# A change to a kernel

A Trainium2 kernel in Tile. Each change is traced through the code before it is run; then its result is given, and at the end why.

## The inputs

From the reference program:

~~~python
D_MODEL = 1024
BATCH = 1
SEQ = 2048
DEPTH = 1
DEC_BATCH = 1
DEC_SEQ = 64
PAST_LEN = 2048
CHUNK = 64
HEAD_DIM = 64
SSM_WIDTH = D_MODEL // 2
SSM_HEADS = SSM_WIDTH // HEAD_DIM
SSM_GROUPS = 2
D_STATE = 128
CONV_W = 4
CONV_DIM = SSM_WIDTH + 2 * SSM_GROUPS * D_STATE
ATTN_WIDTH = D_MODEL - SSM_WIDTH
ATTN_HEADS = ATTN_WIDTH // HEAD_DIM
KV_HEADS = 2
Q_PER_KV = ATTN_HEADS // KV_HEADS
WINDOW = 128
WIN_CHUNKS = WINDOW // CHUNK
D_FF = 256 * math.ceil(8 * D_MODEL / (3 * 256))
IN_COLS = SSM_WIDTH + CONV_DIM + SSM_HEADS + ATTN_WIDTH + 2 * KV_HEADS * HEAD_DIM
V_COL_START = IN_COLS - KV_HEADS * HEAD_DIM
LN_EPS = 1e-5
RMS_EPS = 1e-5
DEEPNORM_ALPHA = (2.0 * DEPTH) ** 0.25
DEEPNORM_BETA = (8.0 * DEPTH) ** -0.25
kernel_name = 'hymba_ssd_swa_sink_alibi_deepnorm_stream_step'
~~~

The reference program's inputs, by name, type and shape:

~~~text
x_prompt: float32 [1, 2048, 1024]
x_sample: float32 [1, 64, 1024]
state_conv: float32 [1, 1, 3, 1024]
state_ssm: float32 [1, 1, 8, 64, 128]
cache_k: float32 [1, 1, 128, 2, 64]
cache_v: float32 [1, 1, 128, 2, 64]
w_in: float32 [1, 1024, 2312]
conv_w: float32 [1, 4, 1024]
conv_b: float32 [1, 1024]
dt_bias: float32 [1, 8]
a_log: float32 [1, 8]
d_skip: float32 [1, 8]
ssm_norm_w: float32 [1, 512]
attn_sinks: float32 [1, 8]
w_out: float32 [1, 1024, 1024]
ln1_g: float32 [1, 1024]
ln1_b: float32 [1, 1024]
w_gate: float32 [1, 1024, 2816]
w_up: float32 [1, 1024, 2816]
w_down: float32 [1, 2816, 1024]
ln2_g: float32 [1, 1024]
ln2_b: float32 [1, 1024]
~~~

## The kernel

This version passes the check below. Parts that the changes do not touch are left out, as marked.

~~~python
import math
from contextlib import ExitStack
from itertools import zip_longest
import concourse.bass as bass
import concourse.tile as tile
from concourse import mybir
from concourse.bass_isa import ReduceOp
from concourse.masks import make_identity
from concourse._compat import with_exitstack
F16 = mybir.dt.float16
BF16 = mybir.dt.bfloat16
F32 = mybir.dt.float32
U32 = mybir.dt.uint32
I32 = mybir.dt.int32
AF = mybir.ActivationFunctionType
ALU = mybir.AluOpType
AX = mybir.AxisListType
PSUM = bass.MemoryType.PSUM
DRAM = bass.MemoryType.DRAM
P = 128
D = 1024
KC = D // P
SEQ = 2048
DSEQ = 64
BLK = 256
NB = SEQ // BLK
DFF = 2816
NF = DFF // P
NP_ = NF // 2
NH = 8
XB = 8
HI = {}
LO = {}
AT = (4,6,7,8)
ALPHA = 2.0 ** 0.25
LN_EPS = 1e-5
RMS_EPS = 1e-5
COL_X, COL_B, COL_C, COL_DT, COL_Q, COL_K = 512, 1024, 1280, 1536, 1544, 2056
VO = 128
DTO = 256
KVW = 264
BK, BV, BQ, BX, BB, BC, BZ = 8, 8, 4, 2, 6, 7, 0
TP = 1.0 / 3.0
@with_exitstack
def layer_kernel(ctx: ExitStack, tc: tile.TileContext, I, O, consts):
    nc = tc.nc
    V, S, G, T, Q = nc.vector, nc.scalar, nc.gpsimd, nc.tensor, nc.sync
    cp = ctx.enter_context(tc.tile_pool(name="cp", bufs=1))
    small = ctx.enter_context(tc.tile_pool(name="small", bufs=4))
    es_w = ExitStack()
    ap_ = es_w.enter_context(tc.tile_pool(name="apool", bufs=9, side="right"))
    dp = ctx.enter_context(tc.tile_pool(name="dp", bufs=1, space=DRAM))
    psm = ctx.enter_context(tc.tile_pool(name="psm", bufs=2, space=PSUM))
    xp = I["x_prompt"].rearrange("b l d -> (b l) d")
    xs = I["x_sample"].rearrange("b l d -> (b l) d")
    def pool(name, stack, **kw):
        return stack.enter_context(tc.tile_pool(name=name, reuse_waits="tile", **kw))
    def bc_ap(ap1d, n):
        return bass.AP(tensor=ap1d.tensor, offset=ap1d.offset, ap=[[0, P], [1, n]])
    def scale_from(amax, inv, s, top=2.0 ** 13, tag="", ps=None):
        pm = small.tile([P, 1], F32, tag="pm" + tag, name="pm")
        if ps is None:
            G.partition_all_reduce(pm, amax, P, ReduceOp.absmax)
        else:
            T.matmul(ps, amax.to_broadcast([P, P]), ident, start=True, stop=True)
            V.tensor_reduce(out=pm, in_=ps, op=ALU.max, axis=AX.X)
        scale_bits(pm, inv, s, top, tag)
    def max3():
        return psx[0].tile([P, P], F32, tag="max", name="pmx")
    psx = []
    def scale_bits(pm, inv, s, top=2.0 ** 13, tag=""):
        pb = small.tile([P, 1], F32, tag="pb" + tag, name="pb")
        V.tensor_scalar(out=pb.bitcast(U32), in0=pm.bitcast(U32), scalar1=0x7F000000, scalar2=0x7F000000,
                        op0=ALU.bitwise_and, op1=ALU.bitwise_xor)
        V.tensor_scalar(out=s, in0=pb, scalar1=2.0 ** 60, scalar2=top, op0=ALU.min, op1=ALU.mult)
        V.reciprocal(inv, s)
    def absmax(out, in_):
        ax = {2: AX.X, 3: AX.XY, 4: AX.XYZ}[len(in_.shape)]
        V.tensor_reduce(out=out, in_=in_, op=ALU.max, axis=ax, apply_absolute_value=True)
    def rsqrt(v, y, n, L=P, tag="rsw"):
        w = small.tile([P, 4], F32, tag=tag, name="rsw")[:L, :n]
        V.tensor_scalar(out=y.bitcast(I32), in0=v.bitcast(I32), scalar1=1, scalar2=None,
                        op0=ALU.arith_shift_right)
        V.tensor_scalar(out=y.bitcast(I32), in0=y.bitcast(I32), scalar1=-1, scalar2=0x5F3759DF,
                        op0=ALU.mult, op1=ALU.add)
        for _ in range(3):
            V.tensor_tensor(out=w, in0=y, in1=y, op=ALU.mult)
            V.scalar_tensor_tensor(out=w, in0=w, scalar=-0.5, in1=v, op0=ALU.mult, op1=ALU.mult)
            V.scalar_tensor_tensor(out=y, in0=w, scalar=1.5, in1=y, op0=ALU.add, op1=ALU.mult)
    def rsqrt1(v, eps, y, L=P):
        w = small.tile([P, 1], F32, tag="rsw1", name="rsw1")[:L]
        V.tensor_scalar(out=v, in0=v, scalar1=eps, scalar2=0.5, op0=ALU.add, op1=ALU.mult)
        V.tensor_scalar(out=y.bitcast(I32), in0=v.bitcast(I32), scalar1=1, scalar2=None,
                        op0=ALU.arith_shift_right)
        V.tensor_scalar(out=y.bitcast(I32), in0=y.bitcast(I32), scalar1=-1, scalar2=0x5EF759DF - 2 ** 31,
                        op0=ALU.mult, op1=ALU.add)
        for _ in range(3):
            V.scalar_tensor_tensor(out=w, in0=y, scalar=v, in1=y, op0=ALU.mult, op1=ALU.mult)
            V.scalar_tensor_tensor(out=y, in0=w, scalar=-1.5, in1=y, op0=ALU.add, op1=ALU.mult)
    def mm3(out, lh, ll, rh, rl, start=True, stop=True, resume=False):
        kw = {"skip_group_check": True} if resume else {}
        T.matmul(out, lh, rh, start=start, stop=False, **kw)
        T.matmul(out, lh, rl, start=False, stop=False, **kw)
        T.matmul(out, ll, rh, start=False, stop=stop, **kw)
    es_a, es_e = ExitStack(), ExitStack()
    ea = pool("ea", es_a, bufs=1, side="right")
    def load_x(src, r0, n, b):
        L = min(n, P)
        ts_ = []
        for t in range((n + P - 1) // P):
            if n < P:
                xt = [ea.tile([P, 512], F32, tag="tmp", bufs=4, name=f"x{b}_{t}_{kk}") for kk in range(2)]
                for kk in range(2):
                    Q.dma_start(out=xt[kk][:L], in_=src[r0:r0 + L, kk * 512:kk * 512 + 512])
            else:
                x_ = ea.tile([P, D], F32, tag="x", bufs=2, name=f"x{b}_{t}")
# ... lines 117 to 120 left out
    def scale_x(ts_, n, ps=None):
        L = min(n, P)
        am = small.tile([P, 2], F32, tag="xam", name="xam")
# ... lines 124 to 130 left out
        am1 = small.tile([P, 1], F32, tag="am", name="am1")
        V.tensor_tensor(out=am1, in0=am[:, 0:1], in1=am[:, 1:2], op=ALU.max)
        xinv = small.tile([P, 2], F32, tag="xinv", name="xinv")
        scale_from(am1, xinv[:, 0:1], xinv[:, 1:2], tag="x", ps=ps)
        return ts_, xinv
    def split_x(ts_, xinv, n, b, parts=False, ps=None):
        L = min(n, P)
        w = min(n, BLK)
        xs_ = [[ea.tile([P, 4, w], F16, tag=f"xh{w}", bufs=XB if w == BLK else 4, name=f"x{b}_{hl}_{kk}")
                for kk in range(2)] for hl in range(2)]
        def part(t, kk):
                xt = ts_[t]
                pt = (ps or psm).tile([P, 4, P], F32, tag="sm" if ps else "mm", name="ptx")
                for k in range(4):
                    T.transpose(pt[:, k, :L], xt[kk][:L, k * P:k * P + P], ident[:L, :L])
                h = xs_[0][kk][:, :, t * P:t * P + L]
                lo = xs_[1][kk][:, :, t * P:t * P + L]
                S.activation(h, pt[:, :, :L], AF.Identity, scale=xinv[:, 1:2])
                V.scalar_tensor_tensor(out=lo, in0=pt[:, :, :L], scalar=xinv[:, 1:2], in1=h,
                                       op0=ALU.mult, op1=ALU.subtract)
# ... lines 151 to 158 left out
    def fetch_w(i, rawp):
        raw = rawp.tile([P, KC, KVW], F32, tag="raw", name=f"raw{i}")
# ... lines 161 to 181 left out
    ident = cp.tile([P, P], F32, name="ident")
    make_identity(nc, ident)
    invw = cp.tile([P, 9], F32, name="invw")
    wsc = cp.tile([P, 9], F32, name="wsc")
    ones = cp.tile([P, 1], F32, name="ones")
    G.memset(ones, 1.0)
    nd = [dp.tile([P, 2, D], F32, name=f"nd{b}", tag=f"nd{b}") for b in range(NB + 1)]
    hd = [[dp.tile([P, 2, 4, P], F16, name=f"hd{b}_{i}", tag=f"hd{b}_{i}") for i in range(8)] for b in range(NB)]
    hds = dp.tile([P, 2, 2, 4, DSEQ], F16, name="hds", tag="hds")
    wsd = [[[dp.tile([P, 2, 4, P], F16, name=f"ws{p}_{m}_{i}", tag=f"ws{p}_{m}_{i}") for i in range(8)]
            for m in range(2)] for p in range(NP_)]
    mix = [dp.tile([P, 2, 2, 2, 4, P] if b < NB else [P, 2, 1, 2, 4, DSEQ], F16, name=f"mix{b}", tag=f"mix{b}")
# ... lines 194 to 198 left out
    def load_w(i, raw):
        w = 256 if i < 8 else KVW
        am = small.tile([P, 1], F32, tag="am", name="am")
        wt = ap_.tile([P, 2, KC, KVW], F16, tag="A", name=f"w{i}")
# ... lines 203 to 219 left out
    ixs = [cp.tile([P, 9], F32, name=f"ix{i}") for i in range(2)]
    xh0 = [split_x(*x_first[0], DSEQ, NB, ps=pss)]
    def first_w(i, raw):
        wA[i] = load_w(i, raw)
        if i == 8:
            xh0.append(split_x(*x_first[1], BLK, 0, ps=pss))
        for j in range(2):
            V.tensor_tensor(out=ixs[j][:, i:i + 1], in0=invw[:, i:i + 1], in1=x_first[j][1][:, 0:1], op=ALU.mult)
    first_w(8, raw8)
    first_w(6, raw6)
    vc = e1.tile([P, P], F32, tag="v", bufs=5, name="vc")
    Q.dma_start(out=vc, in_=I["cache_v"].rearrange("o b t g d -> (o b t) (g d)"))
    vmc = small.tile([P, 1], F32, tag="vmx", bufs=8, name="vmc")
    absmax(vmc, vc)
    ss = ea.tile([P, 4, P], F32, tag="tmp", bufs=4, name="ss")
    Q.dma_start(out=ss, in_=I["state_ssm"].rearrange("o b (j h) p n -> (o b h p) j n", h=2))
    first_w(7, fetch_w(7, rawp))
    triu = e1.tile([P, P], F32, name="triu")
    Q.dma_start(out=triu, in_=consts["triu"])
    abias = e1.tile([P, 4, 192], F32, name="abias")
    sel = cp.tile([P, NH], BF16, name="sel")
# ... lines 241 to 244 left out
    par = cp.tile([P, 84], F32, name="par")
    dts_b = cp.tile([P, NH], F32, name="dtb")
    a_neg = cp.tile([P, NH], F32, name="a_neg")
    dcol = cp.tile([P, 4], F32, name="dcol")
    sink = cp.tile([P, 4], F32, name="sink")
    invm = cp.tile([P, 9], F32, name="invm")
    hsc = cp.tile([P, 2], F32, name="hsc")
    eps = cp.tile([P, 1], F32, name="eps")
    G.memset(eps, 1.0)
    CW = lambda i, c: par[:, i * 8 + c:i * 8 + c + 1]
    CB = lambda c: par[:, 32 + c:33 + c]
    NW = lambda c: par[:, 40 + c:41 + c]
    G1 = par[:, 44:52]
    B1 = par[:, 52:60]
    with tc.tile_pool(name="ld", bufs=1) as ld:
        rows = ld.tile([P, P], F32, name="rows")
# ... lines 261 to 266 left out
        pp = psc.tile([P, P], F32, tag="at", name="pp")
# ... lines 268 to 270 left out
        hv = ld.tile([P, 4, NH], F32, name="hv")
# ... lines 272 to 281 left out
        gm = ld.tile([P, 2], F32, name="gm")
        absmax(gm[:, 0:1], G1)
        absmax(gm[:, 1:2], B1)
        gm2 = ld.tile([P, 2], F32, name="gm2")
        G.partition_all_reduce(gm2, gm, P, ReduceOp.absmax)
        hb = ld.tile([P, 1], F32, name="hb")
# ... lines 288 to 292 left out
    if True:
        def proj_pair(i, xh, n, cols=(0, 1)):
            w = wA[i]
            ps = psm.tile([P, 2, 256], F32, tag="mm", name=f"mm{i}")
            for c in cols:
                for k in range(KC):
                    mm3(ps[:, c, :n], w[:, 0, k, c * P:c * P + P], w[:, 1, k, c * P:c * P + P],
                        xh(0, k, 0, n), xh(1, k, 0, n), start=(k == 0), stop=(k == KC - 1))
            return ps
        def softplus_da(dtr, n, dt, dA):
            sh = [P, 2, NH]
            na = small.tile(sh, F32, tag="sp1", name="na")[:, :n]
            V.scalar_tensor_tensor(out=na, in0=dtr, scalar=-1.0, in1=dtr, op0=ALU.mult, op1=ALU.min)
            u = small.tile(sh, F32, tag="sp2", name="u")[:, :n]
            S.activation(u, na, AF.Exp)
            r = small.tile(sh, F32, tag="sp3", name="r")[:, :n]
            V.tensor_scalar(out=r, in0=u, scalar1=2.0, scalar2=None, op0=ALU.add)
            V.reciprocal(r, r)
            s_ = small.tile(sh, F32, tag="sp4", name="s_")[:, :n]
            V.tensor_tensor(out=s_, in0=u, in1=r, op=ALU.mult)
            t = small.tile(sh, F32, tag="sp5", name="t")[:, :n]
            V.tensor_tensor(out=t, in0=s_, in1=s_, op=ALU.mult)
            q = small.tile(sh, F32, tag="sp6", name="q")[:, :n]
# ... lines 316 to 321 left out
        def in_proj(b, st, xh, ixw):
            sample = b == NB
            n = DSEQ if sample else BLK
            L = min(n, P)
# ... lines 326 to 329 left out
            kT = e1.tile([P, P + BLK], F32, tag="kT", bufs=2, name=f"kT{b}")
            if not sample and b > 0:
                G.tensor_copy(kT[:, :P], st["prev"]["kT"][:, BLK:BLK + P])
            if sample:
                kc_ = e1.tile([P, P], F32, tag="v", bufs=5, name="kc_")
                Q.dma_start(out=kc_[:, :P], in_=I["cache_k"].rearrange("o b t g d -> (o b t) (g d)"))
                pk = psc.tile([P, 512], F32, tag="at", name="pk")
# ... lines 337 to 339 left out
            psv = psm.tile([P, 512], F32, tag="mm", name="psv").rearrange("p (t c) -> p t c", t=2)
# ... lines 341 to 344 left out
            dtr = small.tile([P, 2, NH], F32, tag="dtr", name="dtr")
            for t in range(nt):
# ... lines 347 to 350 left out
                v = e1.tile([P, P], F32, tag="v", bufs=5, name=f"v{b}_{t}")
# ... lines 352 to 355 left out
                vmx = small.tile([P, 1], F32, tag="vmx", bufs=8, name="vmx")
# ... lines 357 to 360 left out
            dt = small.tile([P, 2, NH], F32, tag="dt", name="dt")
            dA = small.tile([P, 2, NH], F32, tag="dA", name="dA")
# ... lines 363 to 366 left out
            bm_ = small.tile([P, 1], F32, tag="bm", name="bm")
# ... lines 368 to 371 left out
            msc = small.tile([P, 1], F32, tag="msc", name="msc")
            if sample or b == 0:
                scale_from(bm_, invm[:, b:b + 1], msc, tag="m")
            xT = e1.tile([P, 4, BLK], F32, tag="xT", bufs=2, name=f"xT{b}")
            bcT = e1.tile([P, 4, BLK], F32, tag="bcT", bufs=2, name=f"bcT{b}")
            hist = small.tile([P, 3, 8], F32, tag="hist", bufs=3, name=f"hist{b}")
            for i, (wi, dst, c2) in enumerate(((6, bcT, 0), (7, bcT, 2), (2, xT, 0), (3, xT, 2))):
# ... lines 379 to 381 left out
                cin = ea.tile([P, 2, BLK + 3], F32, tag="cin", bufs=4, name=f"cin{b}_{i}")
# ... lines 383 to 385 left out
                cc = ea.tile([P, 2, BLK], F32, tag="tmp", bufs=4, name="cc")[:, :, :n]
# ... lines 387 to 391 left out
                th = ea.tile([P, 2, BLK], F32, tag="tmp", bufs=4, name="th")[:, :, :n]
# ... lines 393 to 395 left out
            zs = e1.tile([P, 4, BLK], F32, tag="zs", bufs=2, name=f"zs{b}")
            for i in range(2):
                yield
                ps = proj_pair(i, xh, n)
                zt = ea.tile([P, 2, BLK], F32, tag="tmp", bufs=4, name="zt")[:, :, :n]
                th = ea.tile([P, 2, BLK], F32, tag="tmp", bufs=4, name="zth")[:, :, :n]
# ... lines 402 to 406 left out
            for i in range(2):
                yield
                ps = proj_pair(4 + i, xh, n)
                q = e1.tile([P, 4, 2, 64], F32, tag="q", bufs=4, name=f"q{b}_{i}")
# ... lines 411 to 415 left out
        def mixers(st, Sst):
            b, n = st["b"], st["n"]
            L, nt = st["L"], st["nt"]
            for t in range(nt):
                my = eb.tile([P, 2, 4, L], F16, tag="my", bufs=4, name=f"my{b}_{t}")
                late = (st["bm"], b) if t == 0 and not st["sample"] and b else None
                Sst = ssd_tile(t, L, st["xT"], st["bcT"], st["zs"], st["dt"], st["dA"], Sst, my, st["msc"], late)
                Q.dma_start(out=mix[b][:, 0, t], in_=my)
            for t in range(nt):
                mo = eb.tile([P, 2, 4, L], F16, tag="mo", bufs=3, name=f"mo{b}_{t}")
# ... lines 426 to 429 left out
        def softplus_da_L(dtr, dt, dA, L):
            G.memset(dtr[:, 1], 0.0)
            G.memset(dtr[64:, 0], 0.0)
            softplus_da(dtr, 2, dt, dA)
        def ssd_tile(t, L, xT, bcT, zs, dt, dA, Sst, my, msc, late):
            tok = slice(t * P, t * P + L)
            dAt, dtt = dA[:L, t], dt[:L, t]
            pB = pss.tile([P, 512], F32, tag="sm", name="pB")
# ... lines 438 to 440 left out
            d3 = eb.tile([P, P], F32, tag="d3", bufs=1, name="d3")
# ... lines 442 to 445 left out
            c3 = eb.tile([P, P], BF16, tag="c3", bufs=1, name="c3")[:, :L]
# ... lines 447 to 450 left out
            cs = small.tile([P, NH], F32, tag="cs", name="cs")
            V.tensor_copy(cs[:L], pB[:L, 256:264])
            btok = eb.tile([P, 256], F32, tag="bt", bufs=1, name="btok")
            S.activation(btok[:L], pB[:L, :256], AF.Copy)
            te = small.tile([P, 2, NH], F32, tag="te", name="te")
            if L < P:
                G.memset(te[:, 0], 0.0)
            ex = eb.tile([P, 4, P], F32, tag="ex", bufs=1, name="ex")
            pcb = pss.tile([P, 2, 256], F32, tag="sm", name="pcb")
# ... lines 460 to 463 left out
            cbm = eb.tile([P, 2, P], F32, tag="cbm", bufs=1, name="cbm")
# ... lines 465 to 467 left out
            for g in range(2):
                cum = pss.tile([P, 4, P], F32, tag="sm", name="cum")
# ... lines 470 to 475 left out
                seg = eb.tile([P, 4, P], F32, tag="seg", bufs=3, name="seg")
# ... lines 477 to 489 left out
            px = pss.tile([P, 512], F32, tag="sm", name="px")
            for j in range(4):
                T.transpose(px[:L, j * P:j * P + P], xT[:, j, tok], ident)
            xdt = eb.tile([P, NH, 64], F32, tag="xdt", bufs=1, name="xdt")
            V.tensor_tensor(out=xdt[:L], in0=px[:L].rearrange("p (h d) -> p h d", d=64),
                            in1=dtt.unsqueeze(2).to_broadcast([L, NH, 64]), op=ALU.mult)
            xw = eb.tile([P, NH, 64], F32, tag="xw", bufs=1, name="xw")
            G.tensor_tensor(out=xw[:L], in0=xdt[:L], in1=te[:L, 0].unsqueeze(2).to_broadcast([L, NH, 64]),
                            op=ALU.mult)
            po = pss.tile([P, 4, P], F32, tag="sm", name="po")
            for j in range(4):
                T.matmul(po[:, j, :L], Sst[:, j * P:j * P + P], bcT[:, 2 + j // 2, tok], start=True, stop=True)
            y = eb.tile([P, 4, P], F32, tag="tmpb", bufs=4, name="y")
            V.tensor_tensor(out=y[:, :, :L], in0=po[:, :, :L], in1=ex[:, :, :L], op=ALU.mult)
            pd = pss.tile([P, 4, P], F32, tag="sm", name="pd")
# ... lines 505 to 511 left out
            pS = pss.tile([P, 512], F32, tag="sm", name="pS")
# ... lines 513 to 515 left out
            Sn = e1.tile([P, 512], F32, tag="S", bufs=2, name="Sn")
# ... lines 517 to 520 left out
            sq = eb.tile([P, 4, P], F32, tag="tmpb", bufs=4, name="sq")
            S.activation(sq[:, :, :L], y[:, :, :L], AF.Square)
            pn = pss.tile([P, 512], F32, tag="sm", name="pn")
# ... lines 524 to 527 left out
            vv = small.tile([P, 2], F32, tag="vv", name="vv")
            V.tensor_scalar(out=vv[:L], in0=pn[:L, 256:258], scalar1=1.0 / 256.0, scalar2=RMS_EPS,
                            op0=ALU.mult, op1=ALU.add)
            rs = small.tile([P, 2], F32, tag="rs", name="rs")
            rsqrt(vv[:L], rs[:L], 2, L)
            V.tensor_scalar(out=rs[:L], in0=rs[:L], scalar1=msc[:L], scalar2=None, op0=ALU.mult)
            pr = pss.tile([P, 2, P], F32, tag="sm", name="pr")
            for g in range(2):
                T.matmul(pr[:, g, :L], rs[:L, g:g + 1].to_broadcast([L, P]), ident[:L, :L], start=True, stop=True)
            ms = eb.tile([P, 4, P], F32, tag="tmpb", bufs=4, name="ms")
            for g in range(2):
# ... lines 539 to 543 left out
        def attn_chunk(b, ci, sample, qT, kT, vt, mo, msc):
            first = b == 0 and not sample
            nk = 192 if not first else min(192, 64 * ci + 64)
            k0 = 64 * ci + 192 - nk
            if first and ci < 2:
                segs = [(vt[1], 0, nk, 0)]
            elif ci % 2 == 0:
# ... lines 551 to 553 left out
            pv = [psc.tile([P, 2, 256], F32, tag="at", name="pscr") for g in range(2)]
# ... lines 555 to 558 left out
            scp = eb.tile([P, 832], F32, tag="sc", bufs=2, name="sc")
            sc = scp[:, 64:].rearrange("p (i k) -> p i k", i=4)
            if len(segs) == 2 and segs[0][1]:
                G.memset(scp[:, :64], 0.0)
            m = small.tile([P, 4], F32, tag="m", name="m")
# ... lines 564 to 568 left out
            nm = small.tile([P, 4], F32, tag="nm", name="nm")
            V.tensor_scalar(out=nm, in0=m, scalar1=-1.0, scalar2=None, op0=ALU.mult)
            es = small.tile([P, 4], F32, tag="es", name="es")
# ... lines 572 to 574 left out
            dn = small.tile([P, 4], F32, tag="dn", name="dn")
# ... lines 576 to 581 left out
            PT = []
            for s_, (v, r0, r1, c0) in enumerate(segs):
                ptp = psc.tile([P, 4, P], F32, tag="at", name="ptp")
                PT.append(eb.tile([P, 4, P], F32, tag="PT", bufs=3, name="PT"))
# ... lines 586 to 589 left out
            pov = psc.tile([P, 4, 64], F32, tag="at", name="pov")
# ... lines 591 to 598 left out
        def finish(st, co, so, ko, vo, sample):
            n, L = st["n"], st["L"]
            ph = pss.tile([P, 512], F32, tag="sm", name="ph")
            T.transpose(ph[:24, :P], st["hist"].rearrange("p i c -> p (i c)"), ident)
            ot = eb.tile([P, 512], F32, tag="tmpb", bufs=4, name="ot")
            V.tensor_copy(ot[:24, :P], ph[:24, :P])
            Q.dma_start(out=co.rearrange("o b i (c p) -> (o b i c) p", p=P), in_=ot[:24, :P])
            pS = pss.tile([P, 512], F32, tag="sm", name="pSo")
            for j in range(4):
                T.transpose(pS[:, j * P:j * P + P], st["S"][:, j * P:j * P + P], ident)
            ot2 = eb.tile([P, 4, P], F32, tag="tmpb", bufs=4, name="ot2")
# ... lines 610 to 613 left out
            pk = pss.tile([P, 512], F32, tag="sm", name="pko")
            T.transpose(pk[:, :P], st["kT"][:, n:n + P], ident)
            ot3 = eb.tile([P, 512], F32, tag="tmpb", bufs=4, name="ot3")
# ... lines 617 to 624 left out
    zh = cp.tile([P, 3, 8], F32, name="zh")
    G.memset(zh, 0.0)
    vm0 = small.tile([P, 1], F32, tag="vmx", bufs=8, name="vm0")
    G.memset(vm0, 0.0)
    hs = par[:, 60:84].rearrange("p (i c) -> p i c", i=3)
    pS0 = psc.tile([P, 512], F32, tag="at", name="pS0")
    for j in range(4):
        T.transpose(pS0[:, j * P:j * P + P], ss[:, j], ident)
    S1 = e1.tile([P, 512], F32, tag="S", bufs=2, name="S1")
# ... lines 634 to 637 left out
    def ahead(b):
        if len(nxt) == 1:
            ts_, xinv = scale_x(nxt[0], BLK, pss.tile([P, P], F32, tag="sm", name="pxm") if b > 1 else None)
            nxt[:] = (xinv,) + split_x(ts_, xinv, BLK, b, parts=True)
# ... lines 642 to 650 left out
    S0 = e1.tile([P, 512], F32, tag="S", bufs=2, name="S0")
    G.memset(S0, 0.0)
    mixers(st, S0)
    woi = cp.tile([P, 2], F32, name="woi")
    wos = cp.tile([P, 4], F32, name="wos")
    wo = []
    def prep_wo():
        raws = []
        am8 = small.tile([P, KC], F32, tag="am8", name="am8")
        wov = I["w_out"].rearrange("o e d -> (o e) d")
        for k2 in range(4):
            raw = ap_.tile([P, 2, D], F32, tag="A", name=f"wor{k2}")
            for i in range(2):
# ... lines 664 to 670 left out
                junk = eb.tile([P, D], F16, tag="tmpb", bufs=4, name="junk")
# ... lines 672 to 674 left out
        am = small.tile([P, 1], F32, tag="am", name="amo")
        absmax(am, am8)
        scale_from(am, woi[:, 0:1], woi[:, 1:2], ps=pss.tile([P, P], F32, tag="sm", name="pwm"))
        V.tensor_scalar(out=wos, in0=par[:, 40:44], scalar1=woi[:, 1:2], scalar2=None, op0=ALU.mult)
        V.tensor_scalar(out=woi[:, 0:1], in0=woi[:, 0:1], scalar1=1.0 / ALPHA, scalar2=None, op0=ALU.mult)
        for k in range(KC):
            if k % 2 == 0:
                wt = ap_.tile([P, 2, 2, D], F16, tag="A", name=f"wo{k}")
# ... lines 683 to 696 left out
    for b in range(1, NB):
        xinv, xh, _ = nxt
        nxt = []
        ixw = small.tile([P, 9], F32, tag="ixw", name="ixw")
# ... lines 701 to 703 left out
        for i, _ in enumerate(in_proj(b, st, xh, ixw)):
            if b + 1 < NB and i == 1:
                nxt.append(load_x(xp, (b + 1) * BLK, BLK, b + 1))
            if b + 1 < NB and i in AT:
                ahead(b + 1)
                nxt[2]()
        del st["prev"]
        if b == NB - 1:
            gb1 = ap_.tile([P, 2, D], F32, tag="A", name="gb1")
# ... lines 713 to 718 left out
    def layer_norm(r, L, eps_, mu_r):
        bs = small.tile([P, 2, 6], F32, tag="bs", name="bs")
        for c in range(2):
            V.bn_stats(out=bs[:L, c], in_=r[:, c * 512:c * 512 + 512])
        ag = small.tile([P, 2], F32, tag="ag", name="ag")
        V.bn_aggr(out=ag[:L], in_=bs[:L])
        V.tensor_scalar(out=ag[:L, 1:2], in0=ag[:L, 1:2], scalar1=eps_, scalar2=None, op0=ALU.add)
        V.tensor_copy(mu_r[:L, 0:1], ag[:L, 0:1])
        rsqrt(ag[:L, 1:2], mu_r[:L, 1:2], 1, L, "rsw2")
    es_2 = ExitStack()
    p2 = pool("p2", es_2, bufs=1, side="right")
    gs_ = cp.tile([P, KC], F32, name="gs_")
    bs_ = cp.tile([P, KC], F32, name="bs_")
    V.tensor_scalar(out=gs_, in0=G1, scalar1=hsc[:, 1:2], scalar2=None, op0=ALU.mult)
    V.tensor_scalar(out=bs_, in0=B1, scalar1=hsc[:, 1:2], scalar2=None, op0=ALU.mult)
    def op_rows(b, t, iv):
        L = P if b < NB else DSEQ
        mt = [p2.tile([P, 2, 4, L], F16, tag="mt", bufs=5, name=f"mt{b}_{t}") for kk in range(2)]
        for kk in range(2):
            Q.dma_start(out=mt[kk], in_=mix[b][:, kk, t])
        r = p2.tile([P, D], F32, tag="x", bufs=4, name="x2")[:L]
        Q.dma_start(out=r, in_=(xp[b * BLK + t * P:b * BLK + t * P + L] if b < NB else xs))
        for hh in range(2):
            cs = slice(hh * 512, hh * 512 + 512)
            ps = psm.tile([P, 512], F32, tag="mm", name="pso")
# ... lines 744 to 748 left out
        mr = small.tile([P, 2], F32, tag="mr", name="mr")
        layer_norm(r, L, LN_EPS / ALPHA ** 2, mr)
        V.tensor_scalar(out=r, in0=r, scalar1=mr[:L, 0:1], scalar2=mr[:L, 1:2],
                        op0=ALU.subtract, op1=ALU.mult)
        return r
    hbs, B0, direct = {}, {}, set()
    def op_cols(b, t, r, trp, trt):
        L = P if b < NB else DSEQ
        hb = hbs.setdefault(b, {})
        for kk in range(2):
            pt = trp.tile([P, 4, P], F32, tag=trt, name="pth")
            for k in range(4):
                T.transpose(pt[:, k, :L], r[:, (4 * kk + k) * P:(4 * kk + k + 1) * P], ident[:L, :L])
            h = p2.tile([P, 4, P], F32, tag="hs", bufs=4, name="hs32")
# ... lines 763 to 770 left out
        def put(out, x, i=None):
            here = b < 4 and i in B0
            ht = B0[i][:, b] if here else p2.tile([P, 2, 4, L], F16, tag="ht", bufs=3, name=f"ht{b}")
            S.activation(ht[:, 0], x, AF.Copy)
            V.tensor_tensor(out=ht[:, 1], in0=x, in1=ht[:, 0], op=ALU.subtract)
            if here:
                direct.add((b, i))
            else:
                Q.dma_start(out=out, in_=ht)
# ... lines 780 to 795 left out
    def out_proj(blocks, trp, trt, todo=None):
        for b in blocks:
            iv = small.tile([P, 1], F32, tag="iv", name="iv")
            V.tensor_tensor(out=iv, in0=invm[:, b:b + 1], in1=woi[:, 0:1], op=ALU.mult)
            for t in range(2 if b < NB else 1):
                r = op_rows(b, t, iv)
                if todo:
                    op_cols(*todo)
                todo = (b, t, r, trp, trt)
        return todo
    EARLY = (0, 1)
# ... lines 807 to 812 left out
    ORD = (1, 6, 2, 7, 5, 4, 3)
    def b_tiles(pool_, h, order):
        return {i: pool_.tile([P, 4, 2, 4, P], F16, tag="B", bufs=len(order), name=f"B{h}_{i}") for i in order}
# ... lines 816 to 823 left out
    invs = cp.tile([P, NP_, 3], F32, name="invs")
    wts = {}
    def w_tiles(p, m, order):
        return {i: p3.tile([P, 2, 4, P], F16, tag=f"w{m}", bufs=10, name=f"w{m}_{p}_{i}") for i in order}
    def bound(raw, junk):
        am = small.tile([P, 2], F32, tag="am2", name="am2")
        for j in range(2):
            S.activation(junk, raw[:, j], AF.Abs, accum_out=am[:, j:j + 1])
        V.tensor_tensor(out=am[:, 0:1], in0=am[:, 0:1], in1=am[:, 1:2], op=ALU.max)
        return am[:, 0:1]
    def prep_w(p, m):
        raw = p3.tile([P, KC, 256], F32, tag="raw", bufs=2, name=f"raw{m}_{p}")
# ... lines 836 to 838 left out
        sc = small.tile([P, 1], F32, tag="fsc", name="fsc")
# ... lines 840 to 844 left out
        def put(i, x):
            S.activation(w[i][:, 0], x, AF.Identity, scale=sc)
            V.scalar_tensor_tensor(out=w[i][:, 1], in0=x, scalar=sc, in1=w[i][:, 0], op0=ALU.mult, op1=ALU.subtract)
            Q.dma_start(out=wsd[p][m][i], in_=w[i])
# ... lines 849 to 861 left out
    def prep_d(h, p):
        raw = p3.tile([P, 2, D], F32, tag="raw", bufs=2, name=f"rawd_{p}")
        Q.dma_start(out=raw, in_=wdv[:, p])
        w = {i: p3r.tile([P, 2, 512], F16, tag="wd", bufs=9, name=f"wd_{p}_{i}")
             for i in ((0,) + ORD if scheme(h, p) else (1, 0, 2, 3))}
        am = bound(raw, w[0].rearrange("p l d -> p (l d)"))
        sc = small.tile([P, 1], F32, tag="fsc", name="fsc")
# ... lines 869 to 872 left out
        def put(i, x):
            S.activation(w[i][:, 0], x, AF.Identity, scale=sc)
            V.scalar_tensor_tensor(out=w[i][:, 1], in0=x, scalar=sc, in1=w[i][:, 0], op0=ALU.mult, op1=ALU.subtract)
# ... lines 876 to 888 left out
    def scheme(h, p):
        return h == 1 and p < NP_ - 2
    def load_ws(p, m, order):
        wts[p, m] = w_tiles(p, m, order)
        for i in order:
            Q.dma_start(out=wts[p, m][i], in_=wsd[p][m][i])
    def get_w(h, p, m):
        if p >= NP_:
            h, p = h + 1, 0
        if h == 2:
            return
        if m == 2:
            prep_d(h, p)
        elif h == 0:
            prep_w(p, m)
        else:
            load_ws(p, m, ORD + (0,))
    sB = p3.tile([P, 2, 2, 4, DSEQ], F16, name="sB")
    Q.dma_start(out=sB, in_=hds)
    gb = {}
    def tmp():
        return p3r.tile([P, 512], F32, tag="a", bufs=10, name="a")
    class Group:
        def __init__(self, B, rows):
            self.B, self.rows, self.acts, self.h = B, rows, {}, rows[0][0][0] // 4
            self.sub = B is sB
            self.q0, self.nq = rows[0][0][0] % 4, len(rows)
            self.qs = slice(self.q0, self.q0 + self.nq)
    ACC = {1: ("a", True), 6: ("b", True), 2: ("a", False), 7: ("c", True), 5: ("d", True), 4: ("c", False),
           3: ("d", False)}
    def products_sample(w):
        ps = psp.tile([P, 2, DSEQ], F32, tag="p", name="pss")
        for f in range(2):
            for kk in range(2):
                a = w[((1, 2), (0, 4))[f][kk]]
                for k in range(4):
                    mm3(ps[:, f], a[:, 0, k], a[:, 1, k], sB[:, kk, 0, k], sB[:, kk, 1, k],
                        start=(kk + k == 0), stop=(kk == 1 and k == 3))
        return ps
    def products(w, g):
        s, B = {}, g.B
        tile4 = lambda x: x.rearrange("p (b c) -> p b c", b=4)[:, :g.nq]
        for i in ORD:
            bk, first = ACC[i]
            if first:
                s[bk] = psp.tile([P, 4, P], F32, tag="p", name="ps")[:, :g.nq]
            ps = s[bk]
            for k in range(4):
                mm3(ps, w[i][:, 0, k], w[i][:, 1, k], B[i][:, g.qs, 0, k], B[i][:, g.qs, 1, k],
                    start=first and k == 0, stop=k == 3, resume=not first)
            if i == 1:
                s["u"] = tile4(tmp())
                S.activation(s["u"], ps, AF.Copy)
            elif i == 6:
                V.tensor_tensor(out=s["u"], in0=ps, in1=s["u"], op=ALU.add)
            elif i == 7:
                s["7"] = tile4(tmp())
                S.activation(s["7"], ps, AF.Copy)
            elif i == 5:
                s["5"] = tile4(tmp())
                S.activation(s["5"], ps, AF.Copy)
                G.tensor_tensor(out=s["7"], in0=s["7"], in1=s["5"], op=ALU.add)
            elif i == 4:
                s["21"] = tile4(tmp())
                V.tensor_tensor(out=s["21"], in0=ps, in1=s["u"], op=ALU.add)
            elif i == 3:
                s["12"] = tile4(tmp())
                V.tensor_tensor(out=s["12"], in0=ps, in1=s["u"], op=ALU.add)
                V.tensor_tensor(out=s["7"], in0=s["7"], in1=s["u"], op=ALU.add)
                s["22"], s["11"] = s["7"], s["a"]
        return s
    CS = ("11", "12", "21", "22")
    def gate(p, groups):
        ig = invs[:, p, 0:1]
        for g in groups:
            if g.sub:
                ps = products_sample(wts[p, 0])
                g.sg = p3r.tile([P, 2, DSEQ], F32, tag="sgs", bufs=2, name="sgs")
                S.activation(g.sg, ps, AF.Silu, scale=ig)
                continue
            s = products(wts[p, 0], g)
            g.sg = {}
            for c in CS:
                o = s["5"] if c == "11" else s[c]
                S.activation(o, s[c], AF.Silu, scale=ig)
                g.sg[c] = o
    def up(h, p, groups):
        iu = invs[:, p, 1:2]
        for g in groups:
            am = small.tile([P, 4], F32, tag="ama", name="ama")
            if g.sub:
                o = g.sg
                V.scalar_tensor_tensor(out=o, in0=products_sample(wts[p, 1]), scalar=iu, in1=o,
                                       op0=ALU.mult, op1=ALU.mult)
                absmax(am[:, 0:1], o)
            else:
                s = products(wts[p, 1], g)
                for j, c in enumerate(CS):
                    o = s["5"] if c == "11" else s[c]
                    V.scalar_tensor_tensor(out=o, in0=s[c], scalar=iu, in1=g.sg[c], op0=ALU.mult, op1=ALU.mult)
                    absmax(am[:, j:j + 1], o)
                    s[c] = o
                absmax(am[:, 0:1], am)
            asc = small.tile([P, 1], F32, tag="asc", name="asc")
            ai = small.tile([P, 1], F32, tag="ai", bufs=8, name="ai")
            scale_from(am[:, 0:1], ai, asc, 2.0 ** 11 if scheme(h, p) and not g.sub else 2.0 ** 13,
                       ps=max3())
            act = {}
            g.acts[p] = act, ai
            def split(at, x):
                S.activation(at[:, 0], x, AF.Identity, scale=asc)
                V.scalar_tensor_tensor(out=at[:, 1], in0=x, scalar=asc, in1=at[:, 0], op0=ALU.mult, op1=ALU.subtract)
            def put(i, x):
                if g.nq == 4:
                    act[i] = p3r.tile([P, 2, 4, P], F16, tag="act", bufs=7, name="act")
                else:
                    if i % 2:
                        two[0] = p3r.tile([P, 2, 2, 2, P], F16, tag="act", bufs=7, name="act2")
                    act[i] = two[0][:, (i - 1) % 2]
                split(act[i], x)
            two = [None]
            if g.sub:
                at = p3r.tile([P, 2, 2, DSEQ], F16, tag="acts", bufs=2, name="acts")
                split(at, o)
                for f in range(2):
                    act[f] = at[:, :, f]
                continue
            a11, a12, a21, a22 = s["11"], s["21"], s["12"], s["22"]
            put(1, a11)
            if not scheme(h, p):
                put(2, a12)
                put(3, a21)
                put(4, a22)
                continue
            put(4, a22)
            G.tensor_tensor(out=a22, in0=a21, in1=a22, op=ALU.add)
            G.tensor_tensor(out=a21, in0=a11, in1=a21, op=ALU.subtract)
            G.tensor_tensor(out=a11, in0=a22, in1=a11, op=ALU.subtract)
            put(6, a11)
            put(2, a12)
            put(7, a21)
            put(5, a22)
            G.tensor_tensor(out=a12, in0=a12, in1=a11, op=ALU.subtract)
            put(3, a12)
    accs = {}
    def acc_init(b, t):
        L = P if b < NB else DSEQ
        if b < NB:
            a = accs[b, t] = p3r.tile([P, D], F32, tag="acc", bufs=8, name=f"acc{b}_{t}")
        else:
            a = accs[b, t] = p3.tile([P, 2, D], F32, tag="raw", bufs=2, name="accn")[:, 0]
        Q.dma_start(out=a[:L], in_=nd[b][:L, t])
    def norms2():
        gb[2] = p3.tile([P, 2, D], F32, tag="raw", bufs=2, name="gb")
        for j, nm in enumerate(("ln2_g", "ln2_b")):
            Q.dma_start(out=gb[2][:, j], in_=bc_ap(I[nm], D))
    def add_to(acc, cs, ps, ai):
        V.scalar_tensor_tensor(out=acc[:, cs], in0=ps, scalar=ai, in1=acc[:, cs], op0=ALU.mult, op1=ALU.add)
    HALF = (slice(0, 512), slice(512, 1024))
    def down_sample(p, g):
        (act, aw), wd = g.acts[p], wts[p, 2]
        pd = psm.tile([P, KC, DSEQ], F32, tag="mm", name="pdt")
        for c in range(KC):
            cs = slice(c % 4 * P, c % 4 * P + P)
            for f in range(2):
                w = wd[((1, 0), (2, 3))[f][c // 4]]
                mm3(pd[:, c], w[:, 0, cs], w[:, 1, cs], act[f][:, 0], act[f][:, 1], start=(f == 0), stop=(f == 1))
        if p == 0:
            accs["s"] = p3r.tile([P, KC, DSEQ], F32, name="accs")
            V.tensor_scalar(out=accs["s"], in0=pd, scalar1=aw, scalar2=None, op0=ALU.mult)
        else:
            V.scalar_tensor_tensor(out=accs["s"], in0=pd, scalar=aw, in1=accs["s"], op0=ALU.mult, op1=ALU.add)
        if p == NP_ - 1:
            acc_init(NB, 0)
            r = accs[NB, 0][:DSEQ]
            for hh in range(2):
                pt = psm.tile([P, 512], F32, tag="mm", name="pst")
                for c in range(4):
                    T.transpose(pt[:DSEQ, c * P:c * P + P], accs["s"][:, 4 * hh + c], ident)
                V.tensor_tensor(out=r[:, HALF[hh]], in0=pt[:DSEQ], in1=r[:, HALF[hh]], op=ALU.add)
    def down_rows(p, g, row, end=False):
        (act, aw), wd = g.acts[p], wts[p, 2]
        b, t = row
        for hh in range(2):
            pd = (psp.tile([P, 512], F32, tag="p", name="pds") if end else
                  psm.tile([P, 512], F32, tag="mm", name="pds"))
            for f in range(2):
                w = wd[((1, 0), (2, 3))[f][hh]]
                a = act[1 + f + 2 * t][:, :, b % 4 - g.q0]
                mm3(pd, a[:, 0], a[:, 1], w[:, 0], w[:, 1], start=(f == 0), stop=(f == 1))
            add_to(accs[row], HALF[hh], pd, aw)
    DORD = (1, 2, 7, 5, 6, 4, 3)
    DACC = {1: ("a", True), 6: ("a", False), 2: ("b", True), 7: ("c", True), 5: ("d", True), 4: ("c", False),
            3: ("d", False)}
    def down(p, g, b):
        (act, ai), wd = g.acts[p], wts[p, 2]
        r1, r2 = accs[b, 0], accs[b, 1]
        c1, c2 = HALF
        if p == 0:
            accs[b, "u"] = p3r.tile([P, 512], F32, tag="accu", bufs=4, name=f"accu{b}")
        u = accs[b, "u"]
        bank = {}
        for i in DORD:
            bk, first = DACC[i]
            if first:
                bank[bk] = (psm.tile([P, 512], F32, tag="mm", name="pd") if bk in "ab" else
                            psp.tile([P, 512], F32, tag="p", name="pd"))
            ps = bank[bk]
            mm3(ps, act[i][:, 0, b % 4], act[i][:, 1, b % 4], wd[i][:, 0], wd[i][:, 1], start=first, stop=True,
                resume=not first)
            if i == 6 and p == 0:
                S.activation(u, ps, AF.Identity, scale=ai)
            elif i == 6:
                add_to(u, slice(0, 512), ps, ai)
            else:
                r, cs = {1: (r1, c1), 2: (r1, c1), 7: (r2, c2), 5: (r2, c2), 4: (r2, c1), 3: (r1, c2)}[i]
                add_to(r, cs, ps, ai)
        if not scheme(g.h, p + 1):
            for r, cs in ((r1, c2), (r2, c1), (r2, c2)):
                G.tensor_tensor(out=r[:, cs], in0=r[:, cs], in1=u, op=ALU.add)
    def row_stats(r, L, mu, var):
        junk = p3r.tile([P, 2, 512], F16, tag="wd", bufs=9, name="junk").rearrange("p l d -> p (l d)")[:L]
        sm = small.tile([P, 2], F32, tag="sm", bufs=2, name="sm")
        S.activation(junk, r, AF.Identity, accum_out=sm[:L, 0:1])
        V.tensor_scalar(out=mu, in0=sm[:L, 0:1], scalar1=1.0 / D, scalar2=None, op0=ALU.mult)
        V.tensor_scalar(out=sm[:L, 0:1], in0=sm[:L, 0:1], scalar1=-1.0 / D, scalar2=None, op0=ALU.mult)
        S.activation(junk, r, AF.Square, bias=sm[:L, 0:1], accum_out=sm[:L, 1:2])
        V.tensor_scalar(out=var, in0=sm[:L, 1:2], scalar1=1.0 / D, scalar2=None, op0=ALU.mult)
    def last(rows, end):
        b, n = rows[0][0], len(rows)
        L = P if b < NB else DSEQ
        mv = small.tile([P, 2, 2], F32, tag="mv", bufs=2, name="mv")[:L]
        rs = small.tile([P, 2], F32, tag="mr", name="rs2")[:L, :n]
        nb = small.tile([P, 2], F32, tag="nb", name="nb")[:L, :n]
        with tc.high_priority(offset=PRI):
            for j, row in enumerate(rows):
                r = accs[row][:L]
                if end and j == 0 and b != 7:
                    row_stats(r, L, mv[:, 0, 0:1], mv[:, 0, 1:2])
                else:
                    bs = small.tile([P, 2, 6], F32, tag="bs", name="bs")
                    for c in range(2):
                        V.bn_stats(out=bs[:L, c], in_=r[:, c * 512:c * 512 + 512])
                    V.bn_aggr(out=mv[:, j], in_=bs[:L])
            for j in range(n):
                rsqrt1(mv[:, j, 1:2], LN_EPS / ALPHA ** 2, rs[:, j:j + 1], L)
                if not end:
                    V.scalar_tensor_tensor(out=nb[:, j:j + 1], in0=mv[:, j, 0:1], scalar=-1.0, in1=rs[:, j:j + 1],
                                           op0=ALU.mult, op1=ALU.mult)
        for j, row in enumerate(rows):
            r = accs[row][:L]
            if end:
                V.scalar_tensor_tensor(out=r, in0=r, scalar=mv[:, j, 0:1], in1=gb[2][:L, 0],
                                       op0=ALU.subtract, op1=ALU.mult)
                V.scalar_tensor_tensor(out=r, in0=r, scalar=rs[:, j:j + 1], in1=gb[2][:L, 1],
                                       op0=ALU.mult, op1=ALU.add)
            else:
                S.activation(r, r, AF.Identity, scale=rs[:, j:j + 1], bias=nb[:, j:j + 1])
                V.tensor_tensor(out=r, in0=r, in1=gb[2][:L, 0], op=ALU.mult)
                G.tensor_tensor(out=r, in0=r, in1=gb[2][:L, 1], op=ALU.add)
            c0 = b * BLK + j * P
            Q.dma_start(out=(O["y_p"].rearrange("b l d -> (b l) d")[c0:c0 + P] if b < NB else
                             O["y_s"].rearrange("b l d -> (b l) d")), in_=r)
    PRI = 400
    def prod(q, g, rows):
        if rows is g.rows[0]:
            ai = g.acts[q][1]
            V.tensor_tensor(out=ai, in0=ai, in1=invs[:, q, 2:3], op=ALU.mult)
        if g.sub:
            down_sample(q, g)
            return
        if q == 0:
            for row in rows:
                acc_init(*row)
        if scheme(g.h, q):
            down(q, g, rows[0][0])
            return
        for row in rows:
            down_rows(q, g, row, g.nq < 4)
    def flush(pend):
        if not pend:
            return
        p, groups = pend
        if p == NP_ - 1:
            norms2()
        for g in reversed(groups):
            for rows in g.rows:
                prod(p, g, rows)
                if p == NP_ - 1:
                    last(rows, False)
    for m in range(3):
        get_w(0, 0, m)
    pend = None
    blocks = lambda b0, b1: [[(b, 0), (b, 1)] for b in range(b0, b1)]
    for h in range(2):
        Bt = {**(b_tiles(p3, h, ORD[:5]) if h else B0), **b_tiles(p3r, h, ORD[5:])}
        for i in ORD:
            for q in range(4):
                if h or (q, i) not in direct:
                    Q.dma_start(out=Bt[i][:, q], in_=hd[4 * h + q][i])
        groups = [Group(Bt, blocks(4 * h, 4 * h + 4))]
        if h == 1:
            groups.append(Group(sB, [[(NB, 0)]]))
        for p in range(NP_ - 2 if h else NP_):
            gate(p, groups)
            flush(pend)
            get_w(h, p + 1, 0)
            if p or h:
                get_w(h, p, 2)
            up(h, p, groups)
            get_w(h, p + 1, 1)
            pend = (p, groups)
    p, p1 = NP_ - 2, NP_ - 1
    ga, gs, gb_ = Group(Bt, blocks(4, 6)), groups[1], Group(Bt, blocks(6, 8))
    gate(p, [ga, gs])
    flush(pend)
    get_w(1, p1, 0)
    get_w(1, p, 2)
    up(1, p, [ga, gs])
    get_w(1, p1, 1)
    gate(p1, [ga, gs])
    load_ws(p, 0, ORD)
    get_w(1, p1, 2)
    up(1, p1, [ga, gs])
    load_ws(p, 1, ORD)
    gate(p, [gb_])
    norms2()
    for g in (gs, ga):
        for rows in g.rows:
            prod(p, g, rows)
            prod(p1, g, rows)
    load_ws(p1, 0, ORD)
    up(1, p, [gb_])
    load_ws(p1, 1, ORD)
    for g in (gs, ga):
        for rows in g.rows:
            last(rows, True)
    gate(p1, [gb_])
    for rows in gb_.rows:
        prod(p, gb_, rows)
    up(1, p1, [gb_])
    for rows in gb_.rows:
        prod(p1, gb_, rows)
        last(rows, True)
_INS = ['x_prompt', 'x_sample', 'state_conv', 'state_ssm', 'cache_k', 'cache_v', 'w_in', 'conv_w', 'conv_b',
        'dt_bias', 'a_log', 'd_skip', 'ssm_norm_w', 'attn_sinks', 'w_out', 'ln1_g', 'ln1_b', 'w_gate', 'w_up',
        'w_down', 'ln2_g', 'ln2_b']
_OUTS = [('y_p', (1, 2048, 1024)), ('y_s', (1, 64, 1024)), ('conv_p', (1, 1, 3, 1024)),
         ('ssm_p', (1, 1, 8, 64, 128)), ('k_p', (1, 1, 128, 2, 64)), ('v_p', (1, 1, 128, 2, 64)),
         ('conv_s', (1, 1, 3, 1024)), ('ssm_s', (1, 1, 8, 64, 128)), ('k_s', (1, 1, 128, 2, 64)),
         ('v_s', (1, 1, 128, 2, 64))]
def _constants():
    import numpy as np
    triu = np.triu(np.ones((P, P), np.float32))
    q = np.arange(64)[:, None] + 128
    dist = np.abs(q - np.arange(192)[None, :]).astype(np.float32)
    abias = np.zeros((P, 4, 192), np.float32)
    for jj in range(2):
        for g in range(2):
            for hp in range(2):
                abias[64 * jj:64 * jj + 64, 2 * g + hp] = -(2.0 ** -(4 * g + 2 * hp + jj + 1)) * dist
    return {"triu": triu, "abias": abias}
def build(shapes):
    import numpy as _np
    import concourse.bacc as _bacc
    nc = _bacc.Bacc("TRN2", target_bir_lowering=False, num_devices=1, dynamic_dma_scratch_size=1024)
    I = {k: nc.dram_tensor(f"in_{k}", shapes[k], F32, kind="ExternalInput").ap() for k in _INS}
    C = {k: nc.dram_tensor(f"c_{k}", v.shape, F32, kind="ExternalInput").ap() for k, v in _constants().items()}
    O = {k: nc.dram_tensor(f"out_{k}", s, F32, kind="ExternalOutput").ap() for k, s in _OUTS}
    with tile.TileContext(nc, schedule_with_timeline_sim=True) as tc:
        layer_kernel(tc, I, O, C)
    return nc
def kernel(**inputs):
    import numpy as _np
    from concourse.bass_utils import run_bass_kernel_spmd as _run
    arrays = {f"in_{k}": _np.ascontiguousarray(inputs[k]) for k in _INS}
    arrays.update({f"c_{k}": v for k, v in _constants().items()})
    nc = build({k: inputs[k].shape for k in _INS})
    r = _run(nc, [arrays], core_ids=[0])
    return tuple(r.results[0][f"out_{k}"] for k, _ in _OUTS)
~~~

## The check

Each version is built for the chip and then run in the instruction-level simulator with its race detector on. The run must end, and the outputs must be finite and agree with the reference within bounds. A version can fail by a data race, a semaphore race, a deadlock, NaN or inf, wrong values, a read of memory that it has not written, or a refusal by the build. The simulator fills memory that was never written with NaN and refuses most reads of bytes that still belong to an earlier tile. Tile gives a tile its slot at its first write; tiles of one tag take their slots in the order in which the code first writes them, while other ready work may be reordered; a deadlock over slots is found when the kernel is built.

## Change 1, to the kernel above

~~~diff
--- before.py
+++ after.py
@@ -1108,7 +1108,7 @@
                 G.tensor_tensor(out=r[:, cs], in0=r[:, cs], in1=u, op=ALU.add)
     def row_stats(r, L, mu, var):
         junk = p3r.tile([P, 2, 512], F16, tag="wd", bufs=9, name="junk").rearrange("p l d -> p (l d)")[:L]
-        sm = small.tile([P, 2], F32, tag="sm", bufs=2, name="sm")
+        sm = small.tile([P, 2], F32, tag="sm", bufs=6, name="sm")
         S.activation(junk, r, AF.Identity, accum_out=sm[:L, 0:1])
         V.tensor_scalar(out=mu, in0=sm[:L, 0:1], scalar1=1.0 / D, scalar2=None, op0=ALU.mult)
         V.tensor_scalar(out=sm[:L, 0:1], in0=sm[:L, 0:1], scalar1=-1.0 / D, scalar2=None, op0=ALU.mult)
@@ -1117,13 +1117,13 @@
     def last(rows, end):
         b, n = rows[0][0], len(rows)
         L = P if b < NB else DSEQ
-        mv = small.tile([P, 2, 2], F32, tag="mv", bufs=2, name="mv")[:L]
-        rs = small.tile([P, 2], F32, tag="mr", name="rs2")[:L, :n]
+        mv = small.tile([P, 2, 2], F32, tag="mv", bufs=6, name="mv")[:L]
+        rs = small.tile([P, 2], F32, tag="rs2", bufs=6, name="rs2")[:L, :n]
         nb = small.tile([P, 2], F32, tag="nb", name="nb")[:L, :n]
         with tc.high_priority(offset=PRI):
             for j, row in enumerate(rows):
                 r = accs[row][:L]
-                if end and j == 0 and b != 7:
+                if end and (b == 6 or j == 0 and b != 7):
                     row_stats(r, L, mv[:, 0, 0:1], mv[:, 0, 1:2])
                 else:
                     bs = small.tile([P, 2, 6], F32, tag="bs", name="bs")
@@ -1224,9 +1224,9 @@
         for rows in g.rows:
             last(rows, True)
     gate(p1, [gb_])
+    up(1, p1, [gb_])
     for rows in gb_.rows:
         prod(p, gb_, rows)
-    up(1, p1, [gb_])
     for rows in gb_.rows:
         prod(p1, gb_, rows)
         last(rows, True)
~~~

### Trace

1. The hunks in order.
 - `row_stats`: the `sm` tag in pool `small` goes from 2 to 6 slots.
 - `last`: `mv` goes from 2 to 6 slots. `rs` leaves the shared tag `mr` for a new tag `rs2` with 6 slots.
 - `last`: the branch choosing `row_stats` becomes `end and (b == 6 or j == 0 and b != 7)`. Its call line is unchanged context.
 - Tail: `up(1, p1, [gb_])` moves ahead of the loop of `prod(p, gb_, rows)`.

2. Space. `sm` and `mv` add four slots each and `rs2` adds six, so 14 slots of 8 or 16 bytes, 32 bytes each if padded: 448 bytes per partition. The total of `small` and the other pools cannot be formed from printed lines, and the growth is small. Tag `mr` keeps its user in `op_rows`, `mr = small.tile([P, 2], F32, tag="mr", name="mr")`, so nothing loses its source.

3. Does the moved `up` run out of slots and deadlock at build? Tag `act` has 7 slots. For `gb_`, `nq` is 2, and `scheme(1, p)` is `h == 1 and p < NP_ - 2`, false for p = 9 and p1 = 10. So each `up` makes puts 1, 2, 3, 4, giving two `act2` tiles. With both `up` calls ahead of the `prod` calls, four tiles are live; `ga`'s four were consumed by `prod(p, g, rows)` and `prod(p1, g, rows)` earlier in code. Four of 7 fit.

4. Tag `a`, 10 slots. `gate(p1, [gb_])` leaves four tiles alive in `g.sg` (`s["5"]`, `12`, `21`, and `7` as `22`). The moved `up` allocates five through `products`: u, 7, 5, 21, 12. That is nine, and no `prod` on this path through `down_rows` takes tag `a`. Tag `ai` has 8 slots; the tail makes six. No cycle arises here.

5. Tag `wd`, 9 slots. `wts[9, 2]` and `wts[10, 2]` hold 4 each (`prep_d` gives `(1, 0, 2, 3)` when `scheme` is false), leaving one for `junk`. The junks of blocks 8, 4 and 5 pass through that slot in turn, each released after its Square. In block 6 two junks are made, after `prod(p, ...)` and `prod(p1, gb_, rows)` for block 6; again one slot suffices, since each junk depends only on finished accumulators. The moved `up` touches no `wd`.

6. Data of the moved `up`: it reads `wts[p1, 1]`, filled by `load_ws(p1, 1, ORD)` earlier, and `g.sg` from the `gate` just above. It writes `g.acts[10]`, a separate key from `g.acts[9]`, so `prod(p, ...)` still finds its own `act` and `ai`. `ai` is multiplied by `invs` only when `rows is g.rows[0]`, once per q. The move is harmless.

7. Now the branch, by hand for `last(rows, True)`.
 - b = 8: one row, j = 0, `row_stats` fills `mv[:, 0]`; j = 1 does not exist.
 - b = 4 and 5: j = 0 takes `row_stats`, j = 1 takes `V.bn_aggr(out=mv[:L...` in the form `out=mv[:, j]`, filling `mv[:, 1]`.
 - b = 7: both rows take `bn_aggr`.
 - b = 6: both rows now take `row_stats`.

8. Where does row 1 of block 6 put its statistics? The call reads `row_stats(r, L, mv[:, 0, 0:1], mv[:, 0, 1:2])`, with index 0 written literally rather than `j`. At j = 1 it overwrites row 0's mean and variance, and no line writes `mv[:, 1]` in this tile.

9. Next, `for j in range(n): rsqrt1(mv[:, j, 1:2], ...)` with n = 2. At j = 1 its first instruction, `V.tensor_scalar(out=v, in0=v, scalar1=eps, ...)`, reads `mv[:, 1, 1:2]`, which was never written under this tile. Counting `mv` tiles: blocks 0 to 3 make four through `flush`, then 8, 4, 5, 6, so block 6 is the eighth. In plain rotation over six slots it falls on the slot of block 1, whose bytes belong to an earlier tile. On an unused slot the bytes would be unwritten fill. Both cases are the same class of fault.

10. Weighing. The read in step 9 happens on every schedule, because no other writer exists. Row 0 being normalised with row 1's mean would give wrong values too, but only after that refused read, and `mv[:, 1, 0:1]` is read later still. Space and slot order show no earlier build failure in the printed lines. The forecast is a refused read of `mv[:, 1, 1:2]` in `rsqrt1` for block 6.

Verdict before the run: it reads memory that it has not written, or goes out of bounds (chance of passing: 3 in 100).

### Result

The version read memory that it had not written, or went out of bounds.

~~~text
RuntimeError: Attempt to read data for sbuf tensor mv_25470 (id: 2714) accessed memory that's potentially conflicting with
  - mv_18029 (line 1120, id: 1999)
~~~

## Trying a fix

Steps 8 and 9 found this fault: `mv_25470` is the `mv` of block 6, whose `mv[:, 1]` no line writes, and `mv_18029`, line 1120, is the earlier tile whose bytes lie there. The repair has to put each row's statistics at its own index `j` in the `row_stats` call.

~~~diff
--- before.py
+++ after.py
@@ -1125,5 +1125,5 @@
                 r = accs[row][:L]
                 if end and (b == 6 or j == 0 and b != 7):
-                    row_stats(r, L, mv[:, 0, 0:1], mv[:, 0, 1:2])
+                    row_stats(r, L, mv[:, j, 0:1], mv[:, j, 1:2])
                 else:
                     bs = small.tile([P, 2, 6], F32, tag="bs", name="bs")
~~~

With index `j`, row 1 of block 6 fills `mv[:, 1]` before `rsqrt1` reads it, and row 0 keeps its own mean and variance; for every other block `j` is 0 there, so nothing changes. The remaining risk is the change's other half: two junks on tag `wd` in block 6 and the earlier `up`, with four `act2` tiles of 7 and nine `a` tiles of 10. Those counts fit, and the build already passed. Chance of passing: 93 in 100.

The patched version passed the check.

The run confirms that with index `j` the read goes through and the outputs agree with the reference; it says nothing of a chip, where the patched version was not run. The patch cures the fault and gives up nothing of the change: block 6 still sends both rows through `row_stats`, and the moved `up` and the slot counts stay. The code shows no other place to mend.

## Why change 1 failed

The rule that decides the case is the check's own: the simulator refuses most reads of bytes that still belong to an earlier tile, and the read of `mv[:, 1, 1:2]` in `rsqrt1` is one of those.

In the kernel before the change, the condition `end and j == 0 and b != 7` let only j = 0 reach the call, where the literal 0 equals j, and `bn_aggr` filled `mv[:, j]` for the rest.

A chip would be harmed too, by the code: row 0 would be normalised with row 1's statistics and row 1 with stale bytes (not run).

The trace in hindsight. The forecast of the trace was right, and steps 8 and 9 decided it. The rotation that step 9 uses to give block 6's tile the slot of block 1 is an assumption, and the message does not say which block owned the earlier tile; it settles only that the bytes belonged to an earlier tile rather than being unwritten fill.

The second fault, row 0's statistics overwritten, is gone in the patched version. That version keeps the moved `up` and the slot counts, so its pass agrees with steps 2 to 6 in the simulator.

Step 7 misquotes a call as `V.bn_aggr(out=mv[:L...`, where the code has only the `out=mv[:, j]` that the step then gives.

To carry over. When a condition is widened so that more loop trips reach a call, check that call for literal indices that were right only for the one trip it served, and check that every column the later loop reads still has a writer.
